# A change to a kernel

A Trainium2 kernel in raw Bass for eight cores. Each change is traced through the code before it is run; then its result is given, and at the end why.

## The inputs

From the reference program:

~~~python
D_MODEL = 1024
BATCH = 8
SEQ = 2048
DEPTH = 2
DEC_BATCH = 128
DEC_SEQ = 8
PAST_LEN = 16384
PAGE_SIZE = 128
LRU_WIDTH = 3 * D_MODEL // 2
LRU_BLOCKS = 8
LRU_BLOCK = LRU_WIDTH // LRU_BLOCKS
LRU_CONV = 4
LRU_C = 8.0
GLA_HEADS = 4
GLA_DK = D_MODEL // (2 * GLA_HEADS)
GLA_DV = D_MODEL // GLA_HEADS
GLA_RANK = 16
GLA_TAU = 16.0
GLA_CHUNK = 64
D_FF = ((8 * D_MODEL // 3 + 127) // 128) * 128
FFN_CONV = 3
NORM_EPS = 1e-6
IN_SIZES = (LRU_WIDTH, LRU_WIDTH, GLA_HEADS * GLA_DK, GLA_HEADS * GLA_DK, GLA_HEADS * GLA_DV,
            GLA_HEADS * GLA_DV, GLA_RANK, D_MODEL, D_MODEL)
N_IN = sum(IN_SIZES)
kernel_name = "hybrid_rglru_gla_convffn_adaln_step"
def setup_inputs(seed: int = 0) -> dict:
    key = jax.random.key(seed)
    ks = iter(jax.random.split(key, 40))
    f32 = jnp.float32
    def nrm(shape, scale=1.0):
        return jax.random.normal(next(ks), shape, f32) * scale
    D = D_MODEL
    a0 = jax.random.uniform(next(ks), (DEPTH, LRU_WIDTH), f32, 0.9, 0.999)
    s = a0 ** (1.0 / LRU_C)
    lam = jnp.log(s) - jnp.log1p(-s)
    return {
        'x_prompt': nrm((BATCH, SEQ, D)),
        'x_sample': nrm((DEC_BATCH, DEC_SEQ, D)),
        'c_prompt': nrm((BATCH, D)),
        'c_sample': nrm((DEC_BATCH, D)),
        'state_lru_h': nrm((DEPTH, DEC_BATCH, LRU_WIDTH)),
        'state_lru_conv': nrm((DEPTH, DEC_BATCH, LRU_CONV - 1, LRU_WIDTH)),
        'state_gla': nrm((DEPTH, DEC_BATCH, GLA_HEADS, GLA_DK, GLA_DV)),
        'state_ffn_conv': nrm((DEPTH, DEC_BATCH, FFN_CONV - 1, D_FF)),
        'ada_w': nrm((DEPTH, D, 6 * D), 0.3 * D ** -0.5),
        'ada_b': nrm((DEPTH, 6 * D), 0.01),
        'norm_mix_g': 1.0 + nrm((DEPTH, D), 0.02),
        'norm_ffn_g': 1.0 + nrm((DEPTH, D), 0.02),
        'w_in': nrm((DEPTH, D, N_IN), D ** -0.5),
        'lru_conv_w': nrm((DEPTH, LRU_CONV, LRU_WIDTH), LRU_CONV ** -0.5),
        'lru_conv_b': nrm((DEPTH, LRU_WIDTH), 0.01),
        'lru_wa': nrm((DEPTH, LRU_BLOCKS, LRU_BLOCK, LRU_BLOCK), LRU_BLOCK ** -0.5),
        'lru_ba': nrm((DEPTH, LRU_WIDTH), 0.01),
        'lru_wx': nrm((DEPTH, LRU_BLOCKS, LRU_BLOCK, LRU_BLOCK), LRU_BLOCK ** -0.5),
        'lru_bx': nrm((DEPTH, LRU_WIDTH), 0.01),
        'lru_lambda': lam,
        'gla_w_lr': nrm((DEPTH, GLA_RANK, GLA_HEADS * GLA_DK), GLA_RANK ** -0.5),
        'gla_b_lr': nrm((DEPTH, GLA_HEADS * GLA_DK), 0.01),
        'gla_norm_g': 1.0 + nrm((DEPTH, GLA_DV), 0.02),
        'w_branch_a': nrm((DEPTH, LRU_WIDTH, D), LRU_WIDTH ** -0.5),
        'w_branch_b': nrm((DEPTH, GLA_HEADS * GLA_DV, D), (GLA_HEADS * GLA_DV) ** -0.5),
        'w_out': nrm((DEPTH, D, D), D ** -0.5),
        'ffn_w_up': nrm((DEPTH, D, 2 * D_FF), D ** -0.5),
        'ffn_conv_w': nrm((DEPTH, FFN_CONV, D_FF), FFN_CONV ** -0.5),
        'ffn_conv_b': nrm((DEPTH, D_FF), 0.01),
        'ffn_w_down': nrm((DEPTH, D_FF, D), D_FF ** -0.5),
        'final_norm_g': 1.0 + nrm((D,), 0.02),
    }
~~~

## The kernel

This version passes the check below. Parts that the changes do not touch are left out, as marked.

~~~python
import numpy as np
from contextlib import ExitStack
import concourse.bass as bass
import concourse.mybir as mybir
from concourse.bass_utils import run_bass_kernel_spmd
F32 = mybir.dt.float32
BF16 = mybir.dt.bfloat16
AF = mybir.ActivationFunctionType
ALU = mybir.AluOpType
MUL, ADD = ALU.mult, ALU.add
NCORES = 8
D = 1024
# ... lines 13 to 22 left out
NMAX = 768
WMAX = 384
BLOCKS = [[(0, 384, 384, 0), (384, 384, 384, 0)],
# ... lines 26 to 54 left out
    def at(self, *key):
        if self.book.final:
            return self.sem, self.known[key]
        return self.sem, self.step
class Ring:
    def __init__(self, tiles):
        self.tiles, self.i, self.free, self.place, self.was = tiles, 0, [None] * len(tiles), {}, {}
    def give(self, key, sig, *done):
        self.give_at(self.i % len(self.tiles), key, sig, *done)
        self.i += 1
    def give_at(self, i, key, sig, *done):
        assert key not in self.place, key
        self.place[key] = i
        self.was[key] = self.free[i]
        self.free[i] = (sig, done)
    def of(self, *key):
        return self.tiles[self.place[key]]
    def before(self, *key):
        was = self.was[key]
        return was and was[0].at(*was[1])
# ... lines 75 to 77 left out
        self.tiles, self.free, self.place, self.i = tiles, [None] * len(tiles), {}, {}
# ... lines 79 to 87 left out
    def of(self, *key):
        return self.tiles[self.place[key]]
def wait_if(e, was):
    if was:
        e.wait_ge(*was)
# ... lines 93 to 106 left out
def program(book):
# ... lines 108 to 122 left out
    dwab = din("w_ab", (2, 8, 128, 2560))
# ... lines 124 to 140 left out
    with ExitStack() as ctx:
        def sb(name, shape, dt=F32):
            return ctx.enter_context(nc.sbuf_tensor(name, list(shape), dt))
        def sig(name, step=1):
            return Sig(book, ctx, nc, name, step)
# ... lines 146 to 150 left out
        U = sb("U", (128, 28 * NMAX), BF16)
# ... lines 152 to 157 left out
        slab_t = [sb("slab%d" % i, (128, 4096), BF16)[:, :] for i in range(5)]
# ... lines 159 to 168 left out
        scg_t = [R2[:, i * 2048:(i + 1) * 2048] for i in range(3)]
        l_t = [xTf[:, i * WMAX:(i + 1) * WMAX] for i in range(16)] + \
              [R2[:, 6144 + i * 2 * WMAX:6144 + (i + 1) * 2 * WMAX].bitcast(F32) for i in range(8)]
# ... lines 172 to 177 stand in the diff
        s0b_t = [R2[:, 5120 + i * 512:5120 + (i + 1) * 512].rearrange("p (s v) -> p s v", v=256) for i in range(2)] + \
                [U[:, 20992:21504].rearrange("p (s v) -> p s v", v=256)]
        vec = [sb("vecs%d" % l, (128, NV)) for l in range(2)]
# ... lines 181 to 217 left out
        konst = sig("konst")
        in_vec, in_c, in_lri, in_wlr = sig("in_vec", 16), sig("in_c", 16), sig("in_lri", 16), sig("in_wlr", 16)
        in_x = [sig("in_x%d" % k, 16) for k in range(8)]
        re_x = [sig("re_x%d" % k, 16) for k in range(8)]
        st_x, st_y = sig("st_x", 16), sig("st_y", 16)
        in_lc, in_fc = sig("in_lc", 16), sig("in_fc", 16)
        out_lc, out_fc, out_S, out_p = sig("out_lc", 16), sig("out_fc", 16), sig("out_S", 16), sig("out_p", 16)
# ... lines 225 to 232 stand in the diff
        gla_pe, gla_act, gla_dve, gla_pool = sig("gla_pe"), sig("gla_act"), sig("gla_dve"), sig("gla_pool")
        lru_pe, lru_act, lru_dve, lru_pool = sig("lru_pe"), sig("lru_act"), sig("lru_dve"), sig("lru_pool")
        mrg_pe, mrg_act, mrg_dve = sig("mrg_pe"), sig("mrg_act"), sig("mrg_dve")
        prj_pe, prj_dve = sig("prj_pe"), sig("prj_dve")
        ffn_pe, ffn_act, ffn_dve = sig("ffn_pe"), sig("ffn_act"), sig("ffn_dve")
        def smp(g):
            return GROUPS[g][2]
# ... lines 240 to 263 left out
        def heads_s(g, u):
            return SH.get(u, []) if smp(g) else []
# ... lines 266 to 272 left out
        slabs = Ring([(slab_t[i], landed[i]) for i in range(5)])
        scgs = Ring([(scg_t[i], landed_mg[i]) for i in range(3)])
        modgs = Ring([(modg_t, landed_mod)])
        mod_at = {}
# ... lines 277 to 286 stand in the diff
            if which < 2:
                for b in range(2):
                    for k in range(8):
                        gfs.give(("t", l, g, which, b, k), nrm_act, l, g, which, "h", b, k)
                    if BLOCKS[g][b][3]:
                        for k in range(8):
                            gfs.give(("ts", l, g, which, k), nrm_dve, l, g, which, "hs", k)
        orders = [[0, 1, 2, 3, 4]]
# ... lines 295 to 301 stand in the diff
                for i in range(4):
                    slabs.give_at(order[i], ("mod", 0, 2 * i), mod_pe, 0, 2 * i + 1)
                    for j in range(2):
                        mod_at[(0, 2 * i + j)] = (slabs, ("mod", 0, 2 * i), j)
            def put_mods(u, *names):
                ms = mods_br(l, g, u)
                for i, (h, x) in enumerate(ms):
                    if x == "g" and not names:
                        modgs.give(("mod", l, h), mod_pe, l, h)
# ... lines 311 to 320 left out
            put("D", "gl0", lru_pe, "i", 1, 2)
            put("E", "v0", gla_pe, "v", 0, ntile(g) - 1)
            put("E", "xl1", lru_pe, "i", 3, 2)
            put("B", "v1", gla_pe, "v", 1, ntile(g) - 1)
            put_mods(2, "D", "B")
            put("C", "gl1", lru_pe, "i", 3, 2)
            put("A", "og0", gla_pe, "og", 3, 1)
            if smp(g):
                put("D", "og1", gla_pe, "og", 7, 1)
            put("B", "xl2", lru_pe, "i", 5, 2)
            put("A" if smp(g) else "D", "gl2", lru_pe, "i", 5, 2)
# ... lines 332 to 346 stand in the diff
            return [m for j, m in enumerate(hs) if j * n // len(hs) == i]
        def place(l, g):
            if l == 0 and g == 0:
                place_norm(0, 0, 0)
            place_slabs(l, g)
            for b in range(2):
                for h in range(4):
                    gfs.give(("e1", l, g, b, h), gla_dve, l, g, "cum", b, h)
                    gfs.give(("cum", l, g, b, h), gla_act, l, g, "E2", b, h)
                    gfs.give(("E1", l, g, b, h), gla_dve, l, g, "qd", b, h)
                    gfs.give(("E2", l, g, b, h), gla_dve, l, g, "kd", b, h)
            for t in range(GROUPS[g][1]):
                if smp(g) and t == 3:
                    kess.give_at(1, (l, g, t + 1), gla_pool, l, g, "km", 3)
                    atms.give_at(1, (l, g, t + 1), gla_pe, l, g, "oA", 3)
                kess.give_at(0 if smp(g) and t == 3 else t % 2, (l, g, t), gla_pe, l, g, "kv", t, 3)
                atms.give_at(0 if smp(g) and t == 3 else t % 2, (l, g, t), gla_pe, l, g, "o", t, 3)
# ... lines 364 to 374 stand in the diff
                    XCs.give((l, g, u, ci), lru_dve, l, g, "yA", u, ci)
                    xbs.give(("xcb", l, g, u, ci), lru_pe, l, g, "i", u, 2)
                    Ts.give((l, g, u, ci), lru_dve, l, g, "scan", u, ci)
                    Ms.give((l, g, u, ci), lru_dve, l, g, "scan", u, ci)
                    Is.give((l, g, u, ci), lru_dve, l, g, "m1", u, ci)
                    Gs.give((l, g, u, ci), lru_dve, l, g, "yA", u, ci)
                    if BLOCKS[g][u % 2][3]:
                        xps.give((l, g, u, ci), lru_dve, l, g, "conv", u, ci)
# ... lines 383 to 413 left out
        def slab(name, l, g):
            if name == "og1" and not smp(g):
                return og1_t, landed_og.at(l, g)
            t, land = slabs.of(name, l, g)
# ... lines 418 to 487 left out
        def pool_slab(e, name, l, g, src, n):
            t, land = slabs.of(name, l, g)
            wait_if(e, slabs.before(name, l, g))
            e.dma_start(out=t[:, 0:n], in_=src).then_inc(*land.up(name, l, g))
# ... lines 492 to 494 left out
        def pool_mod(e, l, h):
            ring, key, half = mod_at[(l, h)]
            t, land = ring.of(*key)
            if half == 0:
                wait_if(e, ring.before(*key))
            e.dma_start(out=t[:, 2048 * half:2048 * half + 2048], in_=dada[l, h]).then_inc(*land.up("mod", l, h))
        def pe_mod(e, l, h, name="all"):
            pe_mods(e, l, [h], name)
        def pe_mods(e, l, hs, name):
# ... lines 504 to 507 left out
            for i, h in enumerate(hs):
                ring, key, half = mod_at[(l, h)]
                t, land = ring.of(*key)
                e.wait_ge(*land.at("mod", l, key[2] if ring is not slabs else key[2] + 1))
# ... lines 512 to 537 left out
        def sp_x(e, g):
            for k in range(8):
                if g > 0 and k == 0:
                    e.wait_ge(*prj_pe.at(1, g - 1, "out", 7, 1))
                e.dma_start(out=x2T[:, k, 0:GN[g]], in_=dx[g][:, k, :]).then_inc(*in_x[k].up(g))
        def sp_store_x(e, g):
            for (mo, b) in dn_order():
                c0, w = BLOCKS[g][b][0:2]
                e.wait_ge(*prj_dve.at(0, g, "dn", mo, b))
# ... lines 547 to 577 left out
        def act_sq(e, l, g, which, b, k):
            c0, w = BLOCKS[g][b][0:2]
            wait_if(e, xbs.before("sq", l, g, which, b, k))
# ... lines 581 to 583 left out
        def act_rs(e, l, g, which, b):
# ... lines 585 to 587 left out
            e.activation(out=ss[:, :w], in_=ss[:, :w], func=AF.Ln, scale=1.0 / D, bias=epsc[:, 0:1]).then_inc(*nrm_act.up(l, g, which, "ln", b))
            e.wait_ge(*nrm_act.at(l, g, which, "ln", b))
            e.activation(out=ss[:, :w], in_=ss[:, :w], func=AF.Exp, scale=-0.5).then_inc(*nrm_act.up(l, g, which, "rs", b))
        def dve_t(e, l, g, which, b, k):
            At = (A1, A2)[which][l]
            c0, w, pw, sw = BLOCKS[g][b]
# ... lines 594 to 598 left out
            wait_if(e, gfs.before("t", l, g, which, b, k))
# ... lines 600 to 602 left out
            if k == 7:
# ... lines 604 to 606 left out
                for k2 in range(8):
                    tmp = gfs.of("ts", l, g, which, k2)
                    t3 = v3(tmp[:, :sw], 8)
                    wait_if(e, gfs.before("ts", l, g, which, k2))
# ... lines 611 to 619 left out
        def act_h(e, l, g, which, b, k):
            c0, w, pw, sw = BLOCKS[g][b]
# ... lines 622 to 633 left out
        def dve_y(e, g, b, k):
# ... lines 635 to 638 left out
            xs = xT[:, k, c0:c0 + w]
# ... lines 640 to 696 left out
        def act_lg(e, l, g, b, h):
            w = BLOCKS[g][b][1]
            e1 = gfs.of("e1", l, g, b, h)
            wait_if(e, gfs.before("e1", l, g, b, h))
# ... lines 701 to 704 left out
        def act_decay(e, l, g, b, h):
            w = BLOCKS[g][b][1]
            cum = gfs.of("cum", l, g, b, h)
            wait_if(e, gfs.before("E1", l, g, b, h))
            e.wait_ge(*gla_dve.at(l, g, "cum", b, h))
            e.activation(out=gfs.of("E1", l, g, b, h)[:, :w], in_=cum[:, :w], func=AF.Exp, scale=-1.0 / 16).then_inc(*gla_act.up(l, g, "E1", b, h))
            wait_if(e, gfs.before("E2", l, g, b, h))
# ... lines 712 to 722 left out
        def dve_cum(e, l, g, b, h):
            w = BLOCKS[g][b][1]
            wait_if(e, gfs.before("cum", l, g, b, h))
# ... lines 726 to 730 left out
        def dve_qk(e, l, g, b, h):
            c0, w, pw, sw = BLOCKS[g][b]
# ... lines 733 to 770 left out
        def act_v(e, l, g, s, t):
            e.wait_ge(*gla_pe.at(l, g, "v", s, t))
            e.copy(out=vTM[g][:, t, s * 512:(s + 1) * 512], in_=banks.of("v", l, g, s, t)).then_inc(*gla_act.up(l, g, "v", s, t))
        def pe_og(e, l, g, items):
            for (c, b) in items:
# ... lines 776 to 781 left out
                proj(e, ps, slab_k(t_, 8, 512), c % 4 * 128, hT, 3 + c0, w).then_inc(*gla_pe.up(l, g, "og", c, b))
        def act_og(e, l, g, items):
            for (c, b) in items:
                c0, w = BLOCKS[g][b][0:2]
                e.wait_ge(*gla_pe.at(l, g, "og", c, b))
                e.activation(out=yBT[g][:, c, c0:c0 + w], in_=banks.of("og", l, g, c, b)[:, :w],
                             func=AF.Silu).then_inc(*gla_act.up(l, g, "og", c, b))
# ... lines 789 to 803 left out
        def act_kes(e, l, g, t):
            wait_if(e, kess.before(l, g, t))
            e.wait_ge(*gla_pe.at(l, g, "kt", t))
            e.copy(out=kess.of(l, g, t), in_=banks.of("kt", l, g, t)[:, 0:256].bitcast(BF16)).then_inc(*gla_act.up(l, g, "kes", t))
        def dve_atm(e, l, g, t):
            wait_if(e, atms.before(l, g, t))
            e.wait_ge(*gla_pe.at(l, g, "at", t))
            m = maskS if t == GROUPS[g][1] else maskP
            e.tensor_tensor(out=v3(atms.of(l, g, t)[:, :], 128), in0=v3(banks.of("at", l, g, t), 128), in1=bcm(m[:], 4),
                            op=MUL).then_inc(*gla_dve.up(l, g, "atm", t))
# ... lines 814 to 848 left out
                e.scalar_tensor_tensor(out=S[:, h, :], in0=S[:, h, :], scalar=scal, in1=KV, op0=MUL, op1=ADD).then_inc(*gla_dve.up(l, g, "S", t, h))
# ... lines 850 to 882 left out
        def dve_on(e, l, g, t):
            po = 12 * (t % 2)
            on = ons.of(l, g, t)
            wait_if(e, ons.before(l, g, t))
# ... lines 887 to 903 left out
        def dve_yB(e, l, g, t):
            ypv = banks.of("yt", l, g, t).bitcast(BF16).rearrange("p (c t) -> p c t", t=128)
            e.wait_ge(*gla_pe.at(l, g, "yt", t))
            e.wait_ge(*gla_act.at(l, g, "og", 7, 0 if t * 128 < BLOCKS[g][0][1] else 1))
            yb = yBT[g][:, 0:8, t * 128:(t + 1) * 128]
            e.tensor_tensor(out=yb, in0=ypv, in1=yb, op=MUL).then_inc(*gla_dve.up(l, g, "yB", t))
# ... lines 910 to 927 stand in the diff
            if h == 0 and 0 in steps:
                e.wait_ge(*gla_act.at(l, g, "kes", t))
            if 0 in steps:
                wait_if(e, kms.before(l, h))
# ... lines 932 to 938 stand in the diff
        def pe_sample(e, l, g, h, steps):
            t = GROUPS[g][1]
            atm, km, qdm = atms.of(l, g, t), v3(kms.of(l, h), 128), qdms.of(l, h)
            if 0 in steps:
# ... lines 943 to 967 left out
        def dve_qdm(e, l, g, h):
            if h == 0:
                for i in range(2):
                    e.memset(qdm_t[i], 0.0).then_inc(*gla_dve.up(l, g, "qdm0", i))
            e.wait_ge(*gla_dve.at(l, g, "qdm0", 1))
            wait_if(e, qdms.before(l, h))
            qd = bass.AP(GF, 4096 + 512 * (h % 2), [[16 * WMAX, 128], [128, 4], [40, 4], [1, 8]])
# ... lines 975 to 981 stand in the diff
                for jj in range(NSQ):
                    sq = NSQ * q + jj
                    op = e.scalar_tensor_tensor(out=sf[:, jj, :], in0=sf[:, jj, :], scalar=Ds[:, h, sq:sq + 1], in1=KV[:, 256 * jj:256 * jj + 256],
                                                op0=MUL, op1=ADD)
                op.then_inc(*gla_dve.up(l, g, "Ss", h, q))
        def pe_xl(e, l, g, u, chunks=range(3)):
            g3, b = unit(u)
            c0, w = BLOCKS[g][b][0:2]
            t, landed_ = slab("xl%d" % g3, l, g)
            if b == 0 and 0 in chunks:
                e.wait_ge(*landed_)
            for ci in chunks:
                ps, was = banks.take("X", ("xl", l, g, u, ci), lru_dve, l, g, "conv", u, ci)
                wait_if(e, was)
                proj(e, ps, tiled_view(t, 0, ci, 8), 0, hT, c0, w + 3).then_inc(*lru_pe.up(l, g, "xl", u, ci))
        def pe_gates(e, l, g, u):
            g3, b = unit(u)
            w = BLOCKS[g][b][1]
            ta, _ = slab("xl%d" % g3, l, g)
            tx, _ = slab("gl%d" % g3, l, g)
# ... lines 1002 to 1004 left out
            for ci in range(3):
                c = 3 * g3 + ci
                prs = [(pi - 7 * g3, k - 3 * g3) for pi, (k, m) in enumerate(LRU_PAIRS) if m == c]
                for name, wv, freed in (("r", wa, "tr"), ("i", wx, "ti")):
# ... lines 1009 to 1012 left out
                    mm.then_inc(*lru_pe.up(l, g, name, u, ci))
        def pe_gl(e, l, g, u, chunks):
# ... lines 1015 to 1019 left out
            for ci in chunks:
                ps, was = banks.take("L", ("gl", l, g, u, ci), lru_act, l, g, "ge", u, ci)
                wait_if(e, was)
                proj(e, ps, tiled_view(t, 0, ci, 8), 0, hT, 3 + c0, w).then_inc(*lru_pe.up(l, g, "gl", u, ci))
        def act_xs(e, l, g, u):
            g3, b = unit(u)
            c0, w, pw, sw = BLOCKS[g][b]
            if not sw:
                return
            for ci in range(3):
                c = 3 * g3 + ci
                xp3 = xps.of(l, g, u, ci)[:, 0:176].rearrange("p (j t) -> p j t", t=11)
                wait_if(e, xps.before(l, g, u, ci))
                if u == 1 and ci == 0:
                    e.wait_ge(*in_lc.at("lc", l))
                e.copy(out=xp3[:, :, 0:3], in_=lcs_t[:, c, :, :]).then_inc(*lru_act.up(l, g, "halo", u, ci))
                e.wait_ge(*lru_pe.at(l, g, "xl", u, ci))
                e.copy(out=xp3[:, :, 3:11], in_=v3(banks.of("xl", l, g, u, ci)[:, 3 + pw:3 + w], 8)).then_inc(*lru_act.up(l, g, "xs", u, ci))
                e.wait_ge(*lru_act.at(l, g, "xs", u, ci))
                e.copy(out=lcs_t[:, c, :, :], in_=xp3[:, :, 8:11]).then_inc(*lru_act.up(l, g, "lc", u, ci))
        def dve_conv(e, l, g, u, ci, j):
            g3, b = unit(u)
            c0, w, pw, sw = BLOCKS[g][b]
            c = 3 * g3 + ci
            ps, xc = banks.of("xl", l, g, u, ci), XCs.of(l, g, u, ci)
            wj = vec[l][:, V_LCW + j * 12 + c:V_LCW + j * 12 + c + 1]
            if j == 3:
# ... lines 1047 to 1059 stand in the diff
            op.then_inc(*lru_dve.up(l, g, "tap", u, ci, j))
            if j == 2:
                if sw:
                    if l == 1 and u == 1 and ci == 0:
                        e.wait_ge(*out_p.at("lc", 0))
# ... lines 1065 to 1072 stand in the diff
            for t in on:
# ... lines 1074 to 1084 stand in the diff
            for ci in range(3):
                wait_if(e, xbs.before("xcb", l, g, u, ci))
                e.wait_ge(*lru_dve.at(l, g, "tap", u, ci, 2))
                e.tensor_copy(out=xbs.of("xcb", l, g, u, ci)[:, :w], in_=XCs.of(l, g, u, ci)[:, :w]).then_inc(*lru_pool.up(l, g, "xcb", u, ci))
        def act_gelu(e, l, g, u, chunks):
# ... lines 1090 to 1095 left out
            for ci in chunks:
                wait_if(e, Gs.before(l, g, u, ci))
                e.wait_ge(*lru_pe.at(l, g, "gl", u, ci))
                e.activation(out=Gs.of(l, g, u, ci)[:, :w], in_=banks.of("gl", l, g, u, ci)[:, :w],
                             func=AF.Gelu_apprx_tanh).then_inc(*lru_act.up(l, g, "ge", u, ci))
        def act_tanh(e, l, g, u):
# ... lines 1102 to 1104 left out
            for ci in range(3):
                c = 3 * g3 + ci
                for name, done, ring, col in (("r", "tr", Ts, 28), ("i", "ti", Is, 40)):
                    wait_if(e, ring.before(l, g, u, ci))
                    e.wait_ge(*lru_pe.at(l, g, name, u, ci))
                    e.activation(out=ring.of(l, g, u, ci)[:, :w], in_=banks.of(name, l, g, u, ci)[:, :w], func=AF.Tanh, scale=0.5,
                                 bias=dr[:, col + c:col + c + 1]).then_inc(*lru_act.up(l, g, done, u, ci))
        def act_exps(e, l, g, u, after=None):
            g3, b = unit(u)
            w = BLOCKS[g][b][1]
            dr = der[l]
            e.wait_ge(*lru_act.at(l, g, "tr", u, 2))
            for ci in range(3):
                c = 3 * g3 + ci
                T, M = Ts.of(l, g, u, ci), Ms.of(l, g, u, ci)
                wait_if(e, Ms.before(l, g, u, ci))
                e.activation(out=M[:, :w], in_=T[:, :w], func=AF.Exp, scale=dr[:, 12 + c:13 + c], bias=dr[:, 12 + c:13 + c]).then_inc(*lru_act.up(l, g, "em", u, ci))
                e.wait_ge(*lru_act.at(l, g, "em", u, ci))
                e.activation(out=T[:, :w], in_=T[:, :w], func=AF.Exp, scale=dr[:, c:c + 1], bias=dr[:, c:c + 1]).then_inc(*lru_act.up(l, g, "ea", u, ci))
                if after:
                    after(ci)
        def act_sqrt(e, l, g, u):
            w = BLOCKS[g][u % 2][1]
            for ci in range(3):
                M = Ms.of(l, g, u, ci)
                e.activation(out=M[:, :w], in_=M[:, :w], func=AF.Sqrt, scale=-1.0, bias=1.0).then_inc(*lru_act.up(l, g, "sq", u, ci))
        def dve_m1(e, l, g, u, ci):
            g3, b = unit(u)
            c0, w, pw, sw = BLOCKS[g][b]
            T, M, I_ = Ts.of(l, g, u, ci), Ms.of(l, g, u, ci), Is.of(l, g, u, ci)
            e.wait_ge(*lru_act.at(l, g, "sq", u, ci))
# ... lines 1136 to 1146 left out
        def dve_m2(e, l, g, u, ci):
            w, pw, sw = BLOCKS[g][u % 2][1:4]
# ... lines 1149 to 1155 left out
        def dve_scan(e, l, g, u, ci):
            g3, b = unit(u)
            c0, w, pw, sw = BLOCKS[g][b]
# ... lines 1159 to 1176 left out
        def dve_hs(e, l, g, u, ci):
            g3, b = unit(u)
            c0, w, pw, sw = BLOCKS[g][b]
# ... lines 1180 to 1185 left out
        def dve_yA(e, l, g, u, ci):
# ... lines 1187 to 1189 left out
            e.wait_ge(*lru_act.at(l, g, "ge", u, ci))
# ... lines 1191 to 1250 left out
        def act_branches(e, l, g):
# ... lines 1252 to 1265 left out
            for u in range(8):
                if heads_s(g, u - 1):
                    act_gelu(e, l, g, u, range(3))
                    for h in heads_s(g, u - 1):
# ... lines 1270 to 1274 left out
                    for t in tiles_at(g, u):
                        act_osq(e, l, g, t)
                    act_gelu(e, l, g, u, [2])
# ... lines 1278 to 1286 stand in the diff
                elif u == 1:
                    for t in next_tile(g, u):
                        act_kes(e, l, g, t)
                    for t in range(3):
                        act_v(e, l, g, 1, t)
# ... lines 1292 to 1306 left out
        def dve_branches(e, l, g):
# ... lines 1308 to 1320 left out
            for u in range(1, 9):
# ... lines 1322 to 1331 left out
                for h in heads_s(g, u - 1):
# ... lines 1333 to 1336 left out
                dve_scan(e, l, g, u - 1, 2)
                dve_yA(e, l, g, u - 1, 1)
                for t in tiles_at(g, u):
# ... lines 1340 to 1345 stand in the diff
                    for t in TN[g].get(u, []):
# ... lines 1347 to 1354 stand in the diff
                    dve_atm(e, l, g, GROUPS[g][1])
                for h in heads_s(g, u):
                    dve_sample(e, l, g, h, range(4))
# ... lines 1358 to 1361 left out
        def pool_branches(e, l, g):
            def put(name):
                src, n = {"v": (dwqv, 4096), "og": (dwqv, 4096), "xl": (dwxl, 3968), "gl": (dwgl, 3968), "ab": (dwab, 2560)}[name[:-1]]
                i = int(name[-1]) + {"v": 2, "og": 4}.get(name[:-1], 0)
                pool_slab(e, name, l, g, src[l, i], n)
# ... lines 1367 to 1378 left out
            for u in range(1, 8):
# ... lines 1380 to 1383 left out
                if u == 1:
                    put("og0")
                    if smp(g):
                        put("og1")
                    else:
                        e.dma_start(out=og1_t, in_=dwqv[l, 5]).then_inc(*landed_og.up(l, g))
                elif u == 3 and g > 0:
                    put("xl3")
# ... lines 1392 to 1403 stand in the diff
                    pool_xcb(e, l, g, u + 1)
                mods(u + 1, "BCDE")
                mods(u + 1, "g")
                if u == (1 if g else 2):
                    put("xl2")
                if u == 2:
                    put("gl2")
# ... lines 1411 to 1417 stand in the diff
                    e.dma_start(out=t[:, 2048:4096], in_=dwmg[l, 1]).then_inc(*land.up("mg01", l, g))
        def sp_branches_out(e, l, g):
            if smp(g):
                e.wait_ge(*lru_dve.at(l, g, "lho", 7, 2))
                e.wait_ge(*lru_act.at(l, g, "lc", 7, 2))
# ... lines 1423 to 1430 left out
        def pe_G(e, l, g, m, name="all", blocks=range(2)):
# ... lines 1432 to 1434 left out
            else:
                t, land = scgs.of("mg", l, g, m)
                landed_, off = land.at("mg", l, g, m), 0
            e.wait_ge(*landed_)
            for b in blocks:
                c0, w = BLOCKS[g][b][0:2]
                for i, x in enumerate("AB"):
                    ps, was = banks.take("LLGG"[2 * b + i] if name == "G" else name, ("g" + x, l, g, m, b), mrg_act, l, g, x, m, b)
                    wait_if(e, was)
                    proj(e, ps, tiled_view(t, off + 1024 * i, 0, 8), 0, hT, 3 + c0, w).then_inc(*mrg_pe.up(l, g, "g" + x, m, b))
        def act_G(e, l, g, m):
            for b in range(2):
                w = BLOCKS[g][b][1]
                for x in "AB":
                    wait_if(e, gfs.before("g" + x, l, g, m, b))
                    e.wait_ge(*mrg_pe.at(l, g, "g" + x, m, b))
                    e.activation(out=gfs.of("g" + x, l, g, m, b)[:, :w], in_=banks.of("g" + x, l, g, m, b)[:, :w],
                                 func=AF.Tanh, scale=0.5).then_inc(*mrg_act.up(l, g, x, m, b))
        def pe_merge(e, l, g):
# ... lines 1454 to 1457 left out
            for (m, b) in merge_order():
# ... lines 1459 to 1469 left out
                mm.then_inc(*mrg_pe.up(l, g, "A", m, b))
                PB, was = banks.take("all", ("B", l, g, m, b), mrg_dve, l, g, "B", m, b)
# ... lines 1472 to 1474 left out
                proj(e, PB, tiled_view(t, 1536, 0, 8), 0, yBT[g], c0, w).then_inc(*mrg_pe.up(l, g, "B", m, b))
                if b == 1 and m < 6:
# ... lines 1477 to 1484 stand in the diff
        def dve_merge(e, l, g):
            for (m, b) in merge_order():
                c0, w = BLOCKS[g][b][0:2]
                for x in "AB":
                    gt = gfs.of("g" + x, l, g, m, b)
                    e.wait_ge(*mrg_act.at(l, g, x, m, b))
                    e.wait_ge(*mrg_pe.at(l, g, x, m, b))
                    e.scalar_tensor_tensor(out=gt[:, :w], in0=gt[:, :w], scalar=1.0, in1=banks.of(x, l, g, m, b)[:, :w],
                                           op0=ADD, op1=MUL).then_inc(*mrg_dve.up(l, g, x, m, b))
                e.wait_ge(*mrg_dve.at(l, g, "B", m, b))
                e.tensor_tensor(out=mrgT[g][:, m, c0:c0 + w], in0=gfs.of("gA", l, g, m, b)[:, :w], in1=gfs.of("gB", l, g, m, b)[:, :w],
# ... lines 1496 to 1508 stand in the diff
                    pool_slab(e, "o%d" % (m - 3), l, g, dwo[l, m - 3], 4096)
            for j in range(2):
                pool_slab(e, "up%d" % j, l, g, dwup[l, j], 4096)
        def dve_resid(e, l, g, name, mo, b, gate_off):
            c0, w, pw, sw = BLOCKS[g][b]
            ps = banks.of(name, l, g, mo, b)
            e.wait_ge(*prj_pe.at(l, g, name, mo, b))
            if name == "out" and b == 0:
                e.wait_ge(*re_x[mo].at(l, g))
            xs = xT[:, mo, c0:c0 + pw]
            op = e.scalar_tensor_tensor(out=xs, in0=ps[:, :pw], scalar=modT[l][:, gate_off + mo, 0:1], in1=xs, op0=MUL, op1=ADD)
            if sw:
                tmp = kes_t[mo % 2][:, 0:2 * sw].bitcast(F32)
                xs = xT[:, mo, c0 + pw:c0 + w]
# ... lines 1523 to 1528 left out
        def pe_out(e, l, g):
# ... lines 1530 to 1532 left out
            for b in range(2):
                c0, w = BLOCKS[g][b][0:2]
                for mo in range(8):
# ... lines 1536 to 1542 left out
                    mm.then_inc(*prj_pe.up(l, g, "out", mo, b))
# ... lines 1544 to 1594 left out
        def pe_up(e, l, g):
            for i, (f, b) in enumerate(up_items()):
# ... lines 1597 to 1605 left out
                proj(e, UG, tiled_view(t, 0, ci, 8), 0, hT, c0 + 1, w + 2).then_inc(*ffn_pe.up(l, g, "ug", f, b))
                UV, was = banks.take("all", ("uv", l, g, f, b), ffn_dve, l, g, "act", f, b)
                wait_if(e, was)
                proj(e, UV, tiled_view(t, 2048, ci, 8), 0, hT, 3 + c0, w).then_inc(*ffn_pe.up(l, g, "uv", f, b))
# ... lines 1610 to 1612 left out
        def act_up(e, l, g):
            items = up_items()
            for i in range(len(items) + 1):
                if i < len(items):
                    f, b = items[i]
                    c0, w, pw, sw = BLOCKS[g][b]
                    ps = banks.of("ug", l, g, f, b)
                    cv = gfs.of("cv", l, g, f, b)
                    wait_if(e, gfs.before("cv", l, g, f, b))
                    e.wait_ge(*ffn_pe.at(l, g, "ug", f, b))
                    e.activation(out=cv[:, :w], in_=ps[:, 2:2 + w], func=AF.Identity, scale=vec[l][:, V_FCW + 44 + f:V_FCW + 45 + f],
                                 bias=vec[l][:, V_FCB + f:V_FCB + f + 1]).then_inc(*ffn_act.up(l, g, "tap", f, b))
                    if sw:
                        xp3 = xps.of("fx", l, g, f)[:, 0:160].rearrange("p (j t) -> p j t", t=10)
                        wait_if(e, xps.before("fx", l, g, f))
# ... lines 1628 to 1630 left out
                        e.copy(out=xp3[:, :, 2:10], in_=v3(ps[:, 2 + pw:2 + w], 8)).then_inc(*ffn_act.up(l, g, "xs", f))
                        e.wait_ge(*ffn_act.at(l, g, "xs", f))
# ... lines 1633 to 1639 left out
        def dve_up(e, l, g):
            items = up_items()
            cw = vec[l][:, V_FCW:V_FCW + 66]
            for i in range(len(items) + 2):
                if i < len(items):
                    f, b = items[i]
                    c0, w, pw, sw = BLOCKS[g][b]
                    ps = banks.of("ug", l, g, f, b)
                    cv = gfs.of("cv", l, g, f, b)
                    e.wait_ge(*ffn_act.at(l, g, "xs", f) if sw else ffn_act.at(l, g, "tap", f, b))
# ... lines 1650 to 1665 left out
                if i > 1:
# ... lines 1667 to 1669 left out
                    e.wait_ge(*ffn_pe.at(l, g, "uv", f, b))
# ... lines 1671 to 1686 left out
        def pe_dn(e, l, g):
            nn = next_norm(l, g)
            after = dn_sums()
            for (mo, b) in dn_order():
# ... lines 1691 to 1700 left out
                mm.then_inc(*prj_pe.up(l, g, "dn", mo, b))
# ... lines 1702 to 1847 left out
        def run_sp(e):
            sp_x(e, 0)
            sp_setup(e)
            for g in range(NG):
                for l in range(2):
                    if smp(g):
                        if l == 1:
                            e.wait_ge(*out_lc.at("c", 0))
                        else:
                            e.wait_ge(*prj_pe.at(1, g - 1, "out", 7, 1))
# ... lines 1858 to 1864 left out
                        sp_x(e, g + 1)
                    sp_ffn_out(e, l, g)
                    if l == 0:
# ... lines 1868 to 1876 stand in the diff
            e.wait_ge(*out_p.at("fc", 1))
        block = ctx.enter_context(nc.Block())
        @block.tensor
        def _(e):
            run_pe(e)
        @block.scalar
        def _(e):
            run_act(e)
        @block.vector
        def _(e):
            run_dve(e)
        @block.gpsimd
        def _(e):
            run_pool(e)
        @block.sync
        def _(e):
# ... lines 1893 to 1907 left out
def kernel(x_prompt, x_sample, c_prompt, c_sample, state_lru_h, state_lru_conv, state_gla, state_ffn_conv,
# ... lines 1909 to 1955 left out
    up = retile(ffn_w_up).reshape(2, 22, 2, 128, 1024).transpose(0, 1, 3, 2, 4)
# ... lines 1957 to 1973 left out
    xs = np.asarray(x_sample, f32)
# ... lines 1975 to 1980 left out
        for g, (t0, nt, smp) in enumerate(GROUPS):
# ... lines 1982 to 2008 left out
        for g, (t0, nt, smp) in enumerate(GROUPS):
# ... lines 2010 to 2022 left out
~~~

## The check

Each version is built for the chip and then run in the instruction-level simulator with its race detector on. The run must end, and the outputs must be finite and agree with the reference within bounds. A version can fail by a data race, a semaphore race, a deadlock, NaN or inf, wrong values, a read of memory that it has not written, or a refusal by the build. The simulator fills memory that was never written with NaN and refuses most reads of bytes that still belong to an earlier tile. The race detector takes semaphore waits and drains, with what follows from them, as order. Queue order serves between TensorE's matmuls and transposes, except in the row-tile case below; on another engine it does not order a compute instruction's write after an earlier compute instruction's read, whatever the distance. It also counts as data races, when nothing orders them, two engines on one PSUM bank and 32-partition quadrant, reads included; two matmuls from different row tiles of one tiling mode into one bank and quadrant; and two Pool instructions in which different Q7 cores both read or both write the same 16 partitions, the cores being counted from each operand's start partition. A wait on an engine's compute instruction covers its earlier compute instructions. Most reads of SBUF or PSUM bytes last written under another tensor's name are refused, padding included.

## Change 1, to the kernel above

~~~diff
--- before.py
+++ after.py
@@ -172,6 +172,7 @@
         kee = sb("kee", (128, 512), BF16)
         km_t = [sb("km%d" % i, (128, 512), BF16)[:, :] for i in range(2)]
         s0f_t = [GF[:, i * 1024:(i + 1) * 1024].bitcast(F32).rearrange("p (s v) -> p s v", v=256) for i in range(4)]
+        s0d_t = [[t[:, i * 1024:(i + 1) * 1024].bitcast(F32).rearrange("p (s v) -> p s v", v=256) for i in range(4)] for t in slab_t]
         qdm_t = [GF[:, 4096 + i * 512:4608 + i * 512].rearrange("p (s t) -> p s t", t=32) for i in range(2)]
         os_t = [GF[:, 5120 + i * 512:5632 + i * 512].bitcast(F32) for i in range(2)] + \
                [U[:, 19456 + i * 512:19968 + i * 512].bitcast(F32) for i in range(2)]
@@ -225,8 +226,8 @@
         landed = [sig("landed%d" % i, 16) for i in range(5)]
         landed_og, landed_mod = sig("landed_og", 16), sig("landed_mod", 16)
         landed_mg = [sig("landed_mg%d" % i, 16) for i in range(3)]
-        s0_in = [sig("s0_in%d" % i, 16) for i in range(4)]
-        s0_out = [sig("s0_out%d" % i, 16) for i in range(4)]
+        s0_in = [sig("s0_in%d" % i, 16) for i in range(8)]
+        s0_out = [sig("s0_out%d" % i, 16) for i in range(8)]
         set_act, set_dve = sig("set_act"), sig("set_dve")
         mod_pe, mod_dve = sig("mod_pe"), sig("mod_dve")
         nrm_pe, nrm_act, nrm_dve, halo = sig("nrm_pe"), sig("nrm_act"), sig("nrm_dve"), sig("halo")
@@ -277,10 +278,10 @@
         gfs = Ring(gf_t)
         xbs = Ring(xb_t)
         kess, atms, ons, kms, qdms = Ring(kes_t), Ring(atm_t), Ring(on_t), Ring(km_t), Ring(qdm_t)
-        s0fs = Ring([(s0f_t[i], s0_in[i], s0_out[i]) for i in range(4)])
+        s0fs = {}
         s0bs = Ring(s0b_t)
         Ts, Ms, Is, Gs, XCs = Ring(l_t[0:4]), Ring(l_t[4:8]), Ring(l_t[8:12]), Ring(l_t[12:16] + l_t[22:23]), Ring(l_t[16:22])
-        xps = Ring([l_t[23][:, 0:192], l_t[23][:, 192:384]])
+        xps = Ring([l_t[23][:, 0:192], l_t[23][:, 192:384], U[:, 20480:20864].bitcast(F32)])
         def place_norm(l, g, which, order=None):
             for (k, b) in order or [(k, b) for b in range(2) for k in range(8)]:
                 xbs.give(("sq", l, g, which, b, k), nrm_pe, l, g, which, b, k)
@@ -295,7 +296,7 @@
         def place_slabs(l, g):
             s = 2 * g + l
             order = orders[-1]
-            orders.append([order[i] for i in ((2, 1, 0, 3, 4) if smp(g) else (0, 1, 3, 4, 2))])
+            orders.append([order[i] for i in ((0, 1, 4, 2, 3) if smp(g) else (0, 1, 3, 4, 2))])
             def put(where, key, sg, *done):
                 slabs.give_at(order["ABCDE".index(where)], (key, l, g), sg, l, g, *done)
             if s == 0:
@@ -332,15 +333,15 @@
             put_mods(4, "C", "E")
             put("E", "xl3", lru_pe, "i", 7, 2)
             put("C", "gl3", lru_pe, "i", 7, 2)
-            put("D" if smp(g) else "A", "mg01", mrg_pe, "gB", 1, 1)
+            put("A", "mg01", mrg_pe, "gB", 1, 1)
             for m in range(8):
-                put(("BADECBAD" if smp(g) else "BDECABDE")[m], "ab%d" % m, mrg_pe, "B", m, 1)
+                put(("BECDABEC" if smp(g) else "BDECABDE")[m], "ab%d" % m, mrg_pe, "B", m, 1)
             for i in range(2):
-                put(("EC" if smp(g) else "CA")[i], "o%d" % i, prj_pe, "out", 4 * i + 3, 1)
+                put(("DA" if smp(g) else "CA")[i], "o%d" % i, prj_pe, "out", 4 * i + 3, 1)
             for j in range(11):
-                put(("BADECBADECB" if smp(g) else "BDECABDECAB")[j], "up%d" % j, ffn_pe, "uv", 2 * j + 1, 1)
+                put(("BECDABECDAB" if smp(g) else "BDECABDECAB")[j], "up%d" % j, ffn_pe, "uv", 2 * j + 1, 1)
             for mo in range(8):
-                put(("ADECBADE" if smp(g) else "DECABDEC")[mo], "dn%d" % mo, prj_pe, "dn", mo, 1)
+                put(("ECDABECD" if smp(g) else "DECABDEC")[mo], "dn%d" % mo, prj_pe, "dn", mo, 1)
         MODS = {("ffn", 0, 0): [(0, h) for h in range(21, 24)] + [(1, h) for h in range(0, 10)] + [(1, 23)]}
         def mods_at(name, l, g, i, n):
             hs = MODS.get((name, l, g), [])
@@ -364,11 +365,13 @@
                 ons.give((l, g, t), gla_pe, l, g, "yt", t)
             if smp(g):
                 ons.give((l, g, GROUPS[g][1]), gla_pe, l, g, "yt", GROUPS[g][1])
+                tiles = s0f_t + s0d_t[orders[-2][3]]
+                s0fs[l] = Ring([(tiles[i], s0_in[i], s0_out[i]) for i in range(8)])
                 for h in range(4):
                     kms.give((l, h), gla_pe, l, g, "kvS", h, 7)
                     qdms.give((l, h), gla_pe, l, g, "oS", h, 7)
                     for q in range(8):
-                        s0fs.give((l, h, q), s0_out[s0fs.i % 4], l, h, q)
+                        s0fs[l].give((l, h, q), s0_out[q], l, h, q)
                         s0bs.give((l, h, q), gla_pe, l, g, "oS", h, q)
             for u in range(8):
                 for ci in range(3):
@@ -910,18 +913,21 @@
         def sp_sample(e, l, g):
             steps = [(h, q) for h in range(4) for q in range(8)]
             def load(h, q):
-                t, land, _ = s0fs.of(l, h, q)
-                wait_if(e, s0fs.before(l, h, q))
+                t, land, _ = s0fs[l].of(l, h, q)
+                wait_if(e, s0fs[l].before(l, h, q))
                 e.dma_start(out=t, in_=dsg[l, NSQ * q:NSQ * q + NSQ, h].rearrange("s k v -> k s v")).then_inc(*land.up(l, h, q))
             e.wait_ge(*gla_dve.at(l, g, "kd", 1, 3))
             for (h, q) in steps[0:4]:
                 load(h, q)
+            e.wait_ge(*gla_pe.at(l, g, "og", 7, 1))
+            for (h, q) in steps[4:8]:
+                load(h, q)
             for i, (h, q) in enumerate(steps):
-                sf, _, gone = s0fs.of(l, h, q)
+                sf, _, gone = s0fs[l].of(l, h, q)
                 e.wait_ge(*gla_dve.at(l, g, "Ss", h, q))
                 e.dma_start(out=ogl[l, 1 + NSQ * q:1 + NSQ * q + NSQ, h].rearrange("s k v -> k s v"), in_=sf).then_inc(*gone.up(l, h, q))
-                for j in ((), (3,), (3,), (3, 4))[i % 4] if i < 28 else ():
-                    load(*steps[i + j])
+                if 2 <= i < 26:
+                    load(*steps[i + 6])
         def pool_sample(e, l, g, h, steps):
             t = GROUPS[g][1]
             kes = kess.of(l, g, t)
@@ -932,7 +938,7 @@
                 e.tensor_tensor(out=v3(kms.of(l, h), 128), in0=bcm(kes[:, 128 * h:128 * h + 128], 4), in1=bc3(M4[:], 128),
                                 op=MUL).then_inc(*gla_pool.up(l, g, "km", h))
             for q in steps:
-                sf, land, _ = s0fs.of(l, h, q)
+                sf, land, _ = s0fs[l].of(l, h, q)
                 wait_if(e, s0bs.before(l, h, q))
                 e.wait_ge(*land.at(l, h, q))
                 e.tensor_copy(out=s0bs.of(l, h, q), in_=sf).then_inc(*gla_pool.up(l, g, "s0b", h, q))
@@ -975,7 +981,7 @@
             e.tensor_copy(out=qd, in_=QD[g][h][:, 512:640].rearrange("p (a j t) -> p a j t", j=4, t=8)).then_inc(*gla_dve.up(l, g, "qdm", h))
         def dve_sample(e, l, g, h, steps):
             for q in steps:
-                sf, land, _ = s0fs.of(l, h, q)
+                sf, land, _ = s0fs[l].of(l, h, q)
                 KV = banks.of("kvS", l, h, q)
                 e.wait_ge(*gla_pool.at(l, g, "s0b", h, q))
                 e.wait_ge(*gla_pe.at(l, g, "kvS", h, q))
@@ -1047,13 +1053,15 @@
                 wait_if(e, XCs.before(l, g, u, ci))
                 if (l, u) == (0, 0) and ci == 0:
                     e.wait_ge(*nrm_dve.at(l, g, 0, "free", 1))
-                e.wait_ge(*(lru_act.at(l, g, "xs", u, ci) if sw else lru_pe.at(l, g, "xl", u, ci)))
+                e.wait_ge(*lru_pe.at(l, g, "xl", u, ci))
                 e.tensor_scalar(out=xc[:, :w], in0=ps[:, 3:3 + w], scalar1=wj, scalar2=vec[l][:, V_LCB + c:V_LCB + c + 1],
                                 op0=MUL, op1=ADD).then_inc(*lru_dve.up(l, g, "tap", u, ci, 3))
                 return
             e.wait_ge(*lru_dve.at(l, g, "tap", u, ci, j - 1 if j else 3))
             op = e.scalar_tensor_tensor(out=xc[:, :pw], in0=ps[:, j:j + pw], scalar=wj, in1=xc[:, :pw], op0=MUL, op1=ADD)
             if sw:
+                if j == 0:
+                    e.wait_ge(*lru_act.at(l, g, "xs", u, ci))
                 xp3 = xps.of(l, g, u, ci)[:, 0:176].rearrange("p (j t) -> p j t", t=11)
                 xs3 = v3(xc[:, pw:w], 8)
                 op = e.scalar_tensor_tensor(out=xs3, in0=xp3[:, :, j:j + 8], scalar=wj, in1=xs3, op0=MUL, op1=ADD)
@@ -1065,8 +1073,7 @@
                     e.tensor_copy(out=LHo[:, c, :], in_=ps[:, pw:pw + 3]).then_inc(*lru_dve.up(l, g, "LHo", u, ci))
                 lru_dve.mark(l, g, "conv", u, ci)
         def dve_conv_woven(e, l, g, u, yB=(), on=(), atm=()):
-            two = BLOCKS[g][u % 2][3] > 0
-            for ci, j in ((0, 3), (1, 3), (0, 0), (1, 0) if two else (2, 3)):
+            for ci, j in ((0, 3), (1, 3), (0, 0), (2, 3)):
                 dve_conv(e, l, g, u, ci, j)
             for t in yB:
                 dve_yB(e, l, g, t)
@@ -1074,11 +1081,11 @@
                 dve_on(e, l, g, t)
             for t in () if on else atm:
                 dve_atm(e, l, g, t)
-            for ci, j in ((0, 1), (1, 1), (0, 2), (1, 2)) if two else ((0, 1), (1, 0), (0, 2), (2, 0), (1, 1), (2, 1)):
+            for ci, j in ((0, 1), (1, 0), (0, 2), (2, 0), (1, 1), (2, 1)):
                 dve_conv(e, l, g, u, ci, j)
             for t in atm if on else ():
                 dve_atm(e, l, g, t)
-            for ci, j in ((2, 3), (2, 0), (2, 1), (2, 2)) if two else ((1, 2), (2, 2)):
+            for ci, j in ((1, 2), (2, 2)):
                 dve_conv(e, l, g, u, ci, j)
         def pool_xcb(e, l, g, u):
             w = BLOCKS[g][u % 2][1]
@@ -1278,9 +1285,9 @@
                 act_tanh(e, l, g, u)
                 for t in tiles_at(g, u):
                     act_ors(e, l, g, t)
-                act_exps(e, l, g, u, (lambda ci: act_v(e, l, g, 0, 2 + ci)) if u == 0 else None)
                 if u < 7:
                     act_xs(e, l, g, u + 1)
+                act_exps(e, l, g, u, (lambda ci: act_v(e, l, g, 0, 2 + ci)) if u == 0 else None)
                 if u == 0:
                     for t in range(5, ntile(g)):
                         act_v(e, l, g, 0, t)
@@ -1340,6 +1347,8 @@
                     dve_S(e, l, g, t, range(2, 4))
                 dve_hs(e, l, g, u - 1, 2)
                 dve_yA(e, l, g, u - 1, 2)
+                for h in heads_s(g, u):
+                    dve_qdm(e, l, g, h)
                 if u < 7:
                     dve_conv_woven(e, l, g, u + 1, TN[g].get(u, []), tiles_at(g, u), next_tile(g, u))
                 elif u < 8:
@@ -1347,8 +1356,6 @@
                         dve_yB(e, l, g, t)
                     for t in tiles_at(g, u):
                         dve_on(e, l, g, t)
-                for h in heads_s(g, u):
-                    dve_qdm(e, l, g, h)
                 for h, _ in mods_br(l, g, u):
                     dve_mod(e, l, h)
                 if smp(g) and u == 3:
@@ -1392,12 +1399,13 @@
                     put("gl3")
                 elif u == 5:
                     put("ab0")
-                    put("ab1")
+                    if not smp(g):
+                        put("ab1")
                 elif u == 7:
+                    put("ab1" if smp(g) else "ab2")
+                    put("ab2" if smp(g) else "ab3")
                     if not smp(g):
-                        put("ab2")
-                    put("ab3")
-                    put("ab4")
+                        put("ab4")
                 for h in heads_s(g, u):
                     pool_sample(e, l, g, h, range(4))
                 if u < 7:
@@ -1411,7 +1419,7 @@
                 if u == 4 and g == 0:
                     put("xl3")
                     put("gl3")
-                if u == (3 if smp(g) else 4):
+                if u == (5 if smp(g) else 4):
                     t, land = slabs.of("mg01", l, g)
                     wait_if(e, slabs.before("mg01", l, g))
                     e.dma_start(out=t[:, 0:2048], in_=dwmg[l, 0]).then_inc(*land.up("mg01", l, g, 0))
@@ -1477,8 +1485,8 @@
                     pe_G(e, l, g, m + 2)
         def act_merge(e, l, g):
             if smp(g):
-                for q in range(4, 8):
-                    e.wait_ge(*s0fs.of(l, 3, q)[2].at(l, 3, q))
+                for q in range(4):
+                    e.wait_ge(*s0fs[l].of(l, 3, q)[2].at(l, 3, q))
                 e.wait_ge(*gla_dve.at(l, g, "on", GROUPS[g][1], 3))
             for m in range(0 if smp(g) else 2, 8):
                 act_G(e, l, g, m)
@@ -1496,13 +1504,16 @@
                                 op=ADD).then_inc(*mrg_dve.up(l, g, "add", m, b))
         def pool_merge(e, l, g):
             e.wait_ge(*gla_pe.at(l, g, "oS", 3, 7) if smp(g) else gla_pe.at(l, g, "o", GROUPS[g][1] - 1, 3))
-            if smp(g):
-                pool_slab(e, "ab2", l, g, dwab[l, 2], 2560)
             for m in range(8):
                 if m < 6:
                     t, land = scgs.of("mg", l, g, m + 2)
                     wait_if(e, scgs.before("mg", l, g, m + 2))
                     e.dma_start(out=t, in_=dwmg[l, m + 2]).then_inc(*land.up("mg", l, g, m + 2))
+                if smp(g) and m == 0:
+                    for q in range(4, 8):
+                        e.wait_ge(*s0fs[l].of(l, 3, q)[2].at(l, 3, q))
+                    pool_slab(e, "ab3", l, g, dwab[l, 3], 2560)
+                    pool_slab(e, "ab4", l, g, dwab[l, 4], 2560)
                 if m < 3:
                     pool_slab(e, "ab%d" % (m + 5), l, g, dwab[l, m + 5], 2560)
                 elif m < 5:
@@ -1868,9 +1879,9 @@
                         sp_store_x(e, g)
                 sp_store_y(e, g)
             e.wait_ge(*st_y.at(NG - 1, 1, 7))
-            for q in range(4, 8):
+            for q in range(8):
                 for l in range(2):
-                    e.wait_ge(*s0fs.of(l, 3, q)[2].at(l, 3, q))
+                    e.wait_ge(*s0fs[l].of(l, 3, q)[2].at(l, 3, q))
             e.wait_ge(*out_lc.at("c", 1))
             e.wait_ge(*out_fc.at(1))
             e.wait_ge(*out_S.at(1, 3))
~~~

### Trace

1. Hunks in order.
 - `s0d_t`: four fp32 views `[128, 2, 256]` of every slab (columns 0:4096 bf16). `xps` gains a third tile, `U[:, 20480:20864]`.
 - `s0_in`, `s0_out`: 4 semaphores each become 8. `s0fs` becomes a dict by layer.
 - `orders`: rotation for the sample group becomes (0,1,4,2,3). Slab letters of mg01, ab, o, up and dn change.
 - `place`: `s0fs[l]` is a ring of 8, four tiles in GF and four in slab D.
 - `sp_sample`: 8 early loads, then load i+6 at step i.
 - `pool_sample`, `dve_sample`: the lookup is `s0fs[l]`.
 - `dve_conv`: tap 3 waits `lru_pe "xl"`; the wait on `lru_act "xs"` moves to j == 0, before the second op.
 - `dve_conv_woven`: one order for every block. ACT: `act_xs(u + 1)` ahead of `act_exps`. DVE: `dve_qdm` ahead of the conv.
 - Pool: ab1, ab2, ab3, ab4 and mg01 move. `act_merge`, `pool_merge` and the tail of `run_sp` wait on other q.

2. Tile arithmetic. Each `s0d_t` entry spans 1024 bf16 = 512 fp32 = 2 x 256; four fill 4096 columns, exactly one slab. The tensor name stays `slab%d`. The xps tile has 384 bf16 = 192 fp32, and its uses need 176 and 160. In U, `os_t` ends at 19456 + 1024 = 20480 and the third `s0b_t` starts at 20992, so 20480:20864 lies between them. The definitions of mrgT and other U users are left out. A write there by `act_xs` or the FFN copy waits for a PE matmul, and that covers earlier PE reads. Both halves of the padded view, 0:3 and 3:11, are written before taps read them. Nothing visible collides.

3. Which slab is D? `place_slabs` appends the next order before `place` evaluates `orders[-2][3]`, so this is the current order's D. D in the sample group holds gl0, og1, then ab3 ("BECDABEC"[3]), then o0. SP waits `gla_pe "og", 7, 1` before loads 4..7, so og1 is no longer read. ab3 is loaded after Pool waits `s0_out[4..7]` at (l,3,q); those stores follow `Ss`, which follows `s0b`. Closed.

4. Load schedule. Keys (h,q) map to tile q. Loads 0..7 have `before` None. At i=2, step 8 is loaded, and its `before` is the store of step 0. At i=14, step 20 waits store 12. At i=25, step 31 waits store 23. Steps 8..31 are all covered. Does a load arrive too late for Pool? Step k is issued once Ss(k-6) is done; the old schedule made step 4 wait for Ss(1), so the new demand is weaker. Could the SP wait on og(7,1) close a cycle? The old Pool code waited for the same signal at u == 3 through mg01 in D, ahead of steps 4..7 of the sample heads, and PE og does not need SP. No cycle is seen.

5. Semaphores of that ring: tile q has its own `s0_in[q]` and `s0_out[q]`, and load (h+1,q) waits store (h,q), so each has one DMA in flight. `act_merge` waits q 0..3, the GF tiles, before gate tiles overwrite GF; `pool_merge` waits q 4..7. Layer 1 increments follow those waits through Pool and DVE. Closed.

6. Slab rotation. A: gl2, mg01, ab4, o1. B: xl2, ab0, ab5. E: xl3, ab1, ab6. C: gl3, ab2, ab7. Pool issues ab0 at u=5 (waits i(5,2)), mg01 later at u=5 (same wait), ab1 and ab2 at u=7 (waits i(7,2), as the old ab3 and ab4 did). The merge issues mg2, ab3, ab4, mg3, ab5, ... o0 at m=3 and o1 at m=4. up runs B E C D A B E C D A B and dn runs E C D A B E C D, so last frees are A dn3, B dn4, E dn5, C dn6, D dn7. The new order A, B, E, C, D is (0,1,4,2,3). ab4 waits gB(1,1), as the old ab2 did at the head of the merge. Consistent.

7. `dve_qdm` earlier: head h waits oS(h-2,7). The memset of GF 4096:5120 comes only after the qd and kd work whose end SP also waits for. It adds no dependency on the conv. No fault found.

8. Weave order for the sample block: (0,3), (1,3), (0,0), (2,3). Tap (2,3) needs xl chunk 2 before conv(0) is finished, so three X banks are needed. The prompt blocks already ran this order with pool "X"; the bank lists are left out. With three xps tiles, xs chunk 2 has conv(u-1, 2) as predecessor, so it no longer waits for conv(u+1, 0). No cycle from printed lines.

9. Now the moved wait. Take the sample group, l=0, unit 1 (block 1, sw > 0), ci=0. PE finishes `xl` and increments `lru_pe "xl"`. Two engines wait on it:
 - ACT: `e.wait_ge(*lru_pe.at(l, g, "xl", u, ci))`, then `e.copy(out=xp3[:, :, 3:11], in_=v3(banks.of("xl", l, g, u, ci)[:, 3 + pw:3 + w], 8))`.
 - DVE: `e.wait_ge(*lru_pe.at(l, g, "xl", u, ci))`, then `e.tensor_scalar(out=xc[:, :w], in0=ps[:, 3:3 + w], ...)` with `ps = banks.of("xl", ...)`.
 Both read the same PSUM bank on all 128 partitions. The Trainium skill's PSUM page says that ScalarE and VectorE reads of one bank and quadrant at once raise `PSUM_COLLISION`, reads against reads included. Before the change DVE waited for `xs`, which put its first read after the ACT copy.

10. Does another edge order the pair? DVE after ACT: the new `xs` wait stands at j == 0, behind the tap-3 read and even behind the first op of j == 0, `in0=ps[:, j:j + pw]`, another read of that bank. The tap waits `XCs.before`, a DVE signal. In iteration u DVE works on unit u-1 (`dve_scan(u - 1, 2)`, `dve_yA(u - 1, 1)`). The ACT results it needs there are "sq" and "ge" of u-1; printed `act_tanh(u)` and `act_ors` precede `act_xs(u + 1)`, and `act_exps(u)` follows it. Nothing printed makes DVE wait for something behind that copy.

11. ACT after DVE: the copy waits `xps.before`, which is conv of two units earlier (None for unit 1), the halo input and PE. None depends on tap 3 of (u+1, ci). For ci=2, tap (2,3) follows (0,0), which waits only xs(0), while xs(2) comes two chunks later on ACT. For ci=1, tap (1,3) comes before any `xs` wait. The pair stays open in units 1, 3, 5 and 7 of both layers.

12. Weighing: the slab reuse of steps 3 to 6 closes through `s0_out` and og(7,1). Left-out PE lines keep a small doubt about chunk order and bank count (step 8). The ACT copy against the DVE tap-3 read of one X bank, met first at unit 1 of the sample group, is unordered on every schedule, and the detector counts it. The forecast is a data race in PSUM.

Verdict before the run: it fails with a data race (chance of passing: 5 in 100).

### Result

The version failed with a data race.

~~~text
PsumBankConflict: PSUM bank conflict (core 0): DVE READ(ps0) and the earlier Activation READ(ps0) both use PSUM bank 0, partitions 0-31, and nothing orders them: the earlier instruction is Activation instruction #1896 and engine DVE is only synchronized with Activation instructions through #1892.
Prior Instruction I-26353 : ACT TensorCopy out=[dt.float32@R2_set+5763:[[6144, 128], [11, 16], [1, 8]]] in=[dt.float32@ps0_set+259:[[512, 128], [1, 128]]]  update:S[lru_act]++1
Current Instruction I-34445 : DVE TensorScalarPtr out=[dt.float32@R2_set+4224:[[6144, 128], [1, 384]]] in=[dt.float32@ps0_set+3:[[512, 128], [1, 384]], dt.float32@vecs0_set+100:[[260, 128], [1, 1]], dt.float32@vecs0_set+112:[[260, 128], [1, 1]]] op0=AluOpType.mult reverse0=False op1=AluOpType.add reverse1=False apply_transpose=False is_tensor_scalar_addr=False is_scalar_tensor_tensor=False is_tensor_tensor_scan=False negate_second_output=False  update:S[lru_dve]++1
~~~

## Trying a fix

Steps 9 and 10 found this: Activation #1896 is the `xs` copy and the DVE instruction tap 3 of unit 1, chunk 0; DVE is ordered only through #1892. Tap 3 must again wait for `xs` in sample blocks, since the `j == 0` wait follows two bank reads.

~~~diff
--- before.py
+++ after.py
@@ -1054,5 +1054,5 @@
                 if (l, u) == (0, 0) and ci == 0:
                     e.wait_ge(*nrm_dve.at(l, g, 0, "free", 1))
-                e.wait_ge(*lru_pe.at(l, g, "xl", u, ci))
+                e.wait_ge(*(lru_act.at(l, g, "xs", u, ci) if sw else lru_pe.at(l, g, "xl", u, ci)))
                 e.tensor_scalar(out=xc[:, :w], in0=ps[:, 3:3 + w], scalar1=wj, scalar2=vec[l][:, V_LCB + c:V_LCB + c + 1],
                                 op0=MUL, op1=ADD).then_inc(*lru_dve.up(l, g, "tap", u, ci, 3))
~~~

Every later DVE read of the bank follows tap 3, which now follows the ACT copy, itself after the matmul. The new risk is a deadlock at tap (2,3), which waits for `xs` of chunk 2 before the `on` and `atm` work. The third `xps` tile frees that copy from the current unit's convolution, and `act_xs` stands ahead of `act_exps`. Hidden faults in the slab moves or the new U tile remain possible, so a pass is likely but not sure. Chance of passing: 76 in 100.

The patched version passed the check.

The passing run confirms the repaired order and shows no deadlock or hidden fault in the check; the patched version was not run on a chip. "unit 1" is inferred, since `V_LCW` is left out. "must" is too strong: other added waits could order the readers. The patch cures the fault. It gives up tap 3 running beside the ACT copy in sample blocks and leaves the `j == 0` wait redundant.

## Why change 1 failed

The rule comes from the PSUM page of the Trainium skill and from the check: ScalarE and VectorE may not use one bank and quadrant unordered, even when both only read. Before the change, tap 3's wait for `xs` in sample blocks put the DVE reads behind the ACT copy. On a chip, overlapping reads raise `PSUM_COLLISION` and mostly return wrong data, by the same page; an actual overlap here was not run.

The trace in hindsight. The forecast was right, and steps 9 to 11 decided it. The message fits unit 1 but, with `V_LCW` left out, does not single it out here.

Step 6, "mg2, ab3, ab4, mg3, ab5": false. At m = 0 Pool issues mg2, ab3, ab4 and ab5; mg3 follows.

Step 11, "None for unit 1": true in layer 0. In layer 1 the FFN's "fx" tiles have likely used `xps`; their placement is left out.

Step 8 rested on left-out bank lists and step 10 on left-out DVE lines. The patched version keeps the weave, the third `xps` tile and the slab reuse, and its pass settles the first doubt for the check. The message, with DVE synchronized only through #1892, settles the second for the reported pair. The race in later units and in layer 1 was not shown by a run.

To carry over. When a wait that orders two engines on one PSUM bank is moved later or swapped for a wait on another instruction, check every access to that bank and quadrant that no longer stands behind the ordering wait. Unless another edge orders it against the other engine's access, the two conflict, even when both only read.
